# A change to a kernel

A Trainium2 kernel in Tile. Each change is traced through the code before it is run; then its result is given, and at the end why.

## The inputs

From the reference program:

~~~python
D_MODEL = 1024
BATCH = 1
SEQ = 1024
DEPTH = 2
N_MIXERS = 2
CONV_EXPAND = 2
CONV_WIDTH = D_MODEL * CONV_EXPAND
CONV_K = 3
HEAD_DIM = 64
HEADS_PER_GROUP = D_MODEL // HEAD_DIM
DILATED_GROUPS = ((128, 1), (512, 4), (2048, 16))
N_GROUPS = len(DILATED_GROUPS)
ATTN_WIDTH = HEADS_PER_GROUP * HEAD_DIM
QKV_COLS = N_GROUPS * 3 * ATTN_WIDTH
BLOCK = 128
N_BUCKETS = 32
MAX_DISTANCE = 2048
EPS = 1e-6
N_CONV_LAYERS = (DEPTH + 1) // 2
N_ATTN_LAYERS = DEPTH // 2
kernel_name = "hybrid_shortconv_dilated_attn_trunk"
_drawn_inputs = setup_inputs
def setup_inputs(seed: int = 0) -> dict:
    key = jax.random.key(seed)
    ks = jax.random.split(key, 12)
    f32 = jnp.float32
    nc, na = N_CONV_LAYERS, N_ATTN_LAYERS
    x = jax.random.normal(ks[0], (BATCH, SEQ, D_MODEL), f32)
    conv_norm = 1.0 + 0.1 * jax.random.normal(ks[1], (nc, D_MODEL), f32)
    conv_w_in = jax.random.normal(ks[2], (nc, D_MODEL, 4 * CONV_WIDTH), f32) * D_MODEL ** -0.5
    conv_w = jax.random.normal(ks[3], (nc, CONV_K, CONV_WIDTH), f32) * CONV_K ** -0.5
    conv_w_out = jax.random.normal(ks[4], (nc, CONV_WIDTH, D_MODEL), f32) * CONV_WIDTH ** -0.5
    attn_norm = 1.0 + 0.1 * jax.random.normal(ks[5], (na, D_MODEL), f32)
    attn_w_in = jax.random.normal(ks[6], (na, D_MODEL, QKV_COLS + ATTN_WIDTH), f32) * D_MODEL ** -0.5
    attn_q_gain = 1.0 + 0.1 * jax.random.normal(ks[7], (na, N_GROUPS, HEAD_DIM), f32)
    attn_k_gain = 1.0 + 0.1 * jax.random.normal(ks[8], (na, N_GROUPS, HEAD_DIM), f32)
    attn_w_out = jax.random.normal(ks[9], (na, ATTN_WIDTH, D_MODEL), f32) * ATTN_WIDTH ** -0.5
    rel_bias = 0.5 * jax.random.normal(ks[10], (N_BUCKETS, N_GROUPS * HEADS_PER_GROUP), f32)
    return {"x": x, "conv_norm": conv_norm, "conv_w_in": conv_w_in, "conv_w": conv_w,
            "conv_w_out": conv_w_out, "attn_norm": attn_norm, "attn_w_in": attn_w_in,
            "attn_q_gain": attn_q_gain, "attn_k_gain": attn_k_gain, "attn_w_out": attn_w_out,
            "rel_bias": rel_bias}
def setup_inputs(seed=0):
    import zlib
    import numpy as np
    out = dict(_drawn_inputs(seed))
    spreads = {}
    factors = {'attn_norm': 4.017, 'attn_q_gain': 8.0, 'attn_k_gain': 8.0}
    for name, (base, spread) in spreads.items():
        noise = np.random.default_rng([zlib.crc32(name.encode()), seed]).standard_normal(out[name].shape)
        drawn = base * np.exp(spread * noise) if base else spread * noise
        out[name] = __import__('jax').numpy.asarray(drawn.astype(out[name].dtype))
    for name, factor in factors.items():
        out[name] = (out[name] * factor).astype(out[name].dtype)
    return out
~~~

## The kernel

This version passes the check below. Parts that the changes do not touch are left out, as marked.

~~~python
import math
from contextlib import ExitStack
import numpy as np
import concourse.bass as bass
import concourse.tile as tile
from concourse import mybir
from concourse._compat import with_exitstack
F32 = mybir.dt.float32
F32R = mybir.dt.float32r
I32 = mybir.dt.int32
AF = mybir.ActivationFunctionType
OP = mybir.AluOpType
AX = mybir.AxisListType
PSUM = bass.MemoryType.PSUM
DRAM = bass.MemoryType.DRAM
P = 128
D = 1024
S = 1024
KT = D // P
HALF = 512
PAD = 64
E = 2048
NE = E // P
H = 16
HP = H // 2
G = 3
EPS = 1e-6
NEG = -1.0e30
@with_exitstack
def trunk(ctx: ExitStack, tc: tile.TileContext, a, out):
    nc = tc.nc
    consts = ctx.enter_context(tc.tile_pool(name="consts", bufs=1))
    dram = ctx.enter_context(tc.tile_pool(name="dram", bufs=1, space=DRAM))
    even = ctx.enter_context(tc.tile_pool(name="even", bufs=1, side="right"))
    nc.gpsimd.memset(even.tile([P, 8], F32, name="even"), 0.0)
    later = []
    def const(name, shape):
        t = consts.tile(shape, F32, name=name)
        later.append((t, name))
        return t
    def load_consts():
        for t, name in later:
            nc.sync.dma_start(t, a[name])
    def raw_row(src):
        raw = wp.tile([P, 1024], F32, name="wraw", tag="wraw", bufs=2)
        nc.sync.dma_start(raw, src)
        return raw
    def rsqrt(pool, src, n, name, y=None):
        if y is None:
            y = pool.tile([P, n], F32, name=name, tag=name)
        t = pool.tile([P, n], F32, name=name + "t", tag=name + "t")
        nc.vector.tensor_scalar(y.bitcast(I32), src.bitcast(I32), -0.5, 1597463007.0, op0=OP.mult, op1=OP.add)
        for _ in range(3):
            nc.vector.tensor_tensor(t, y, y, op=OP.mult)
            nc.vector.scalar_tensor_tensor(t, t, -0.5, src, op0=OP.mult, op1=OP.mult)
            nc.vector.scalar_tensor_tensor(y, t, 1.5, y, op0=OP.add, op1=OP.mult)
        return y
    g1 = consts.tile([P, KT], F32, name="conv_norm")
# ... lines 59 to 64 left out
    ng1 = consts.tile([P, KT], F32, name="ng1")
    ng2 = consts.tile([P, KT], F32, name="ng2")
    nc.vector.tensor_scalar(ng1, g1, -1.0, None, op0=OP.mult)
    ones = consts.tile([P, 1], F32, name="ones")
    nc.gpsimd.memset(ones, 1.0)
    ms2 = consts.tile([P, 8], F32, name="ms2")
    rtok = consts.tile([P, 8], F32, name="rtok")
    er2 = consts.tile([P, 32], F32, name="er2")
    sqacc = consts.tile([P, S], F32, name="sqacc")
    def mean_square(pool, acc, ps, n, view):
        for j in range(n):
            nc.tensor.matmul(ps[:, j:j + 1], view(acc, j), ones, start=True, stop=True)
    def stats(hf, pool, tmp):
        h4 = slice(4 * hf, 4 * hf + 4)
        ps = pool.tile([P, HALF], F32, name="st", tag="st")
        mean_square(tmp, sqacc, ps, 4, lambda t, j: t[:, hf * HALF + j * P:hf * HALF + (j + 1) * P])
        nc.vector.tensor_scalar(ms2[:, h4], ps[:, :4], 1.0 / D, EPS, op0=OP.mult, op1=OP.add)
        rsqrt(tmp, ms2[:, h4], 4, "rt", rtok[:, h4])
    def spread(hf, src, pool):
        cs = slice(hf * HALF, hf * HALF + HALF)
        pb = pool.tile([P, HALF], F32, name="st", tag="st")
        for j in range(4):
            b = hf * 4 + j
            nc.tensor.transpose(pb[:, j * P:(j + 1) * P], src[:, b:b + 1].to_broadcast([P, P]), ident)
        if src is rtok:
            nc.scalar.activation(R1[:, cs], pb, AF.Copy)
# ... lines 91 to 96 left out
    x1d = dram.tile([KT, P, S], F32, name="x1d")
    vecd = dram.tile([G, H, 512], F32, name="vecd")
    sk0 = dram.tile([H, P * 385], F32, name="sk0")
    sk1 = dram.tile([H, P * 385], F32, name="sk1")
    sk2 = dram.tile([H, P * 257], F32, name="sk2")
    qkd = dram.tile([HP, G, 2, P, S], F32, name="qkd")
    vd = dram.tile([HP, G, 2, P, HALF], F32, name="vd")
    zd = dram.tile([HP, P, S], F32, name="zd")
    nld = dram.tile([HP, S, 2, 4], F32, name="nld")
    fd = dram.tile([HP, G, 2, S], F32, name="fd")
    ydc = dram.tile([2, NE, P, HALF], F32, name="ydc")
    def half(hf):
        return slice(hf * HALF, hf * HALF + HALF)
    def blk(t, g, b):
        if g == 0:
            return t[:, b * P:(b + 1) * P]
        if g == 1:
            return t.rearrange("p (n s c) -> p c n s", n=2, c=4)[:, b // 2, b % 2]
        return t.rearrange("p (i r) -> p r i", r=8)[:, b]
    with tc.tile_pool(name="wq", bufs=1) as wq, tc.tile_pool(name="sle", bufs=1) as sle, \
            tc.tile_pool(name="sl", bufs=1) as sl, \
            tc.tile_pool(name="fp", bufs=1, side="right") as fp, \
            tc.tile_pool(name="pp", bufs=3, space=PSUM) as pp, tc.tile_pool(name="cps", bufs=4, space=PSUM) as cps, tc.tile_pool(name="cst", bufs=1, space=PSUM) as cst:
        R2 = sqacc
        B, X = {}, {}
        def block(slot):
            pool = sle if slot in "ef" else sl
            return pool.tile([P, 4, 2, HALF], F32R, name="blk" + slot, tag="blk" + slot)
        def ftile():
            t = fp.tile([P, HALF], F32, name="f", tag="f", bufs=12)
            return t
        def gtile():
            t = cp.tile([P, HALF], F32, name="g", tag="g", bufs=3)
            return t
        def raw_w(src, parts=1):
            t = wq.tile([P, 1024], F32, name="wr", tag="wr", bufs=2)
            for c in range(parts):
                cs = slice(c * 1024 // parts, (c + 1) * 1024 // parts)
                nc.sync.dma_start(t[:, cs], src[:, cs])
            return t
        def split_w(src):
            t = wq.tile([P, 2, HALF], F32R, name="ws", tag="ws", bufs=8)
            nc.scalar.activation(t[:, 0], src, AF.Copy)
            nc.vector.tensor_tensor(t[:, 1], src, t[:, 0].bitcast(F32), op=OP.subtract)
            return t
        def load_x(hf):
            for kt in range(KT):
# ... lines 144 to 147 left out
                if hf == kt == 0:
                    r0 = raw_w(a["conv_w_in"][0, 0], 2)
                hi, lo = (B[kt // 4, hf][:, kt % 4, i] for i in range(2))
                nc.scalar.activation(hi, xt, AF.Copy, scale=g1[:, kt:kt + 1])
                nc.vector.scalar_tensor_tensor(lo, xt, g1[:, kt:kt + 1], hi.bitcast(F32), op0=OP.mult,
                                               op1=OP.subtract)
                if hf == kt == 0:
# ... lines 155 to 159 left out
        def square(hf, kt):
            cs = slice(hf * HALF, hf * HALF + HALF)
            xt = X[hf, kt]
            if kt == 0:
                nc.scalar.activation(sqacc[:, cs], xt, AF.Square)
            else:
                nc.scalar.activation(xt, xt, AF.Square)
                nc.vector.tensor_tensor(sqacc[:, cs], sqacc[:, cs], xt, op=OP.add)
        def mixed(T):
            def x_tile(hf, kt):
                t = ftile()
                nc.sync.dma_start(t, a["x"][hf, kt])
                return t
            def put(n, i, t):
                if i == 0:
                    T[n] = block(" dcef"[n])
                nc.scalar.activation(T[n][:, i, 0], t, AF.Copy)
                nc.vector.tensor_tensor(T[n][:, i, 1], t, T[n][:, i, 0].bitcast(F32), op=OP.subtract)
# ... lines 178 to 194 left out
        def row_stats(hf):
            cs = slice(hf * HALF, hf * HALF + HALF)
            ps = cst.tile([P, HALF], F32, name="st", tag="st")
            mean_square(cp, sqacc, ps, 4, lambda t, j: t[:, hf * HALF + j * P:hf * HALF + (j + 1) * P])
            ms = cp.tile([P, 4], F32, name="ms", tag="ms")
            nc.vector.tensor_scalar(ms, ps[:, :4], 1.0 / D, EPS, op0=OP.mult, op1=OP.add)
            rts[hf] = rsqrt(cp, ms, 4, "rt")
        def row_spread(hf):
            cs = slice(hf * HALF, hf * HALF + HALF)
            rt = rts[hf]
            pb = cst.tile([P, HALF], F32, name="st", tag="st")
            for j in range(4):
                nc.tensor.transpose(pb[:, j * P:(j + 1) * P], rt[:, j:j + 1].to_broadcast([P, P]), ident)
            nc.scalar.activation(R[:, cs], pb, AF.Copy)
            nc.scalar.activation(R2[:, cs], R[:, cs], AF.Square)
        def tables(v):
# ... lines 211 to 215 left out
            def use():
                pv = cst.tile([P, HALF], F32, name="st", tag="st")
                nc.tensor.matmul(pv[:H], rel[:, v * H:(v + 1) * H], oh, start=True, stop=True)
                vs = ftile()[:H]
                nc.scalar.activation(vs, pv[:H], AF.Copy)
                nc.gpsimd.dma_start(vecd[v], vs)
            return use
        def skew(v, h0):
            sk, w = ((sk0, 384), (sk1, 384), (sk2, 256))[v]
            tc.keep_in_program_order(
                nc.gpsimd.dma_start(sk[h0:h0 + 4].rearrange("h (i m) -> i h m", m=w + 1)[:, :, :w],
                                    vecd[v, h0:h0 + 4][None, :, :w].to_broadcast([P, 4, w])))
        def prepare(s1_, s2_):
# ... lines 229 to 231 left out
            def mix(x, y, op):
                t = wq.tile([P, HALF], F32, name="sr", tag="sr", bufs=3)
                nc.gpsimd.tensor_tensor(t, x, y, op=op)
                return t
# ... lines 236 to 253 left out
        def product(ps, w, b, new, end):
            for k in range(4):
                ws = slice(k * P, k * P + P)
                nc.tensor.matmul(ps, w[:, 0, ws], b[:, k, 0], start=new and k == 0, stop=False,
                                 skip_group_check=not new)
                nc.tensor.matmul(ps, w[:, 0, ws], b[:, k, 1], start=False, stop=False, skip_group_check=not new)
                nc.tensor.matmul(ps, w[:, 1, ws], b[:, k, 0], start=False, stop=end and k == 3,
                                 skip_group_check=not new)
        def copied(ps):
            t = ftile()
            nc.scalar.activation(t, ps, AF.Copy)
            return t
        def added(ps, m):
            nc.vector.tensor_tensor(m, ps, m, op=OP.add)
            return m
        def strassen(sources, pair, between, made):
# ... lines 270 to 272 left out
            for n in range(len(sources)):
                now = pair(n, w[n])
                nxt = prepare(*sources[n + 1]) if n + 1 < len(sources) else iter(())
                for at, (name, who) in enumerate(((1, now), (2, now), (4, last), (6, now), (5, now), (3, last), (7, now))):
                    if who is not None:
                        who[name]()
                    between(n, at)
                    got = next(nxt, None)
                    if got is not None and len(w) == n + 1:
                        w.append(got)
                last = now
            last[4]()
            last[3]()
        with tc.tile_pool(name="rp", bufs=1, side="right") as rp, tc.tile_pool(name="cp", bufs=2, side="right") as cp, \
                tc.manual_schedule(engines={mybir.EngineType.PE}):
            R = rp.tile([P, S], F32, name="R")
            rel = cp.tile([33, G * H], F32, name="rel", tag="rel", bufs=1)
            VB, US, TS, SZ = {}, {}, {}, {}
            def vb_of(e):
                if e not in VB:
                    VB[e] = cp.tile([P, 2 + S], F32, name="vb", tag="vb")
                    nc.gpsimd.memset(VB[e][:, 0:2], 0.0)
                return VB[e]
            def gate_z(e, hf, z):
                nc.scalar.activation(z, z, AF.Silu)
                nc.gpsimd.tensor_tensor(z, z, R[:, half(hf)], op=OP.mult)
                SZ[e, hf] = z
            def taps(e, hf):
                t = gtile()
                o, vb = hf * HALF, VB[e]
                nc.scalar.activation(t, vb[:, o:o + HALF], AF.Copy, scale=cw[:, e, 0:1])
                nc.vector.scalar_tensor_tensor(t, vb[:, o + 1:o + 1 + HALF], cw[:, e, 1:2], t, op0=OP.mult, op1=OP.add)
                nc.vector.scalar_tensor_tensor(t, vb[:, o + 2:o + 2 + HALF], cw[:, e, 2:3], t, op0=OP.mult, op1=OP.add)
                TS[e, hf] = t
            def close(e, hf, b):
                t = TS[e, hf]
                nc.vector.tensor_tensor(t, b, t, op=OP.mult)
                nc.gpsimd.tensor_tensor(t, t, SZ[e, hf], op=OP.mult)
                nc.gpsimd.dma_start(ydc[hf, e], t)
            W = {}
            def products(k, hf, pool=cps):
                ps = pool.tile([P, HALF], F32, name="pp", tag="pp")
                for kt in range(KT):
                    w, b = W[k][kt // 4], B[kt // 4, hf]
                    ws = slice(kt % 4 * P, kt % 4 * P + P)
                    nc.tensor.matmul(ps, w[:, 0, ws], b[:, kt % 4, 0], start=(kt == 0), stop=False)
                    nc.tensor.matmul(ps, w[:, 0, ws], b[:, kt % 4, 1], start=False, stop=False)
                    nc.tensor.matmul(ps, w[:, 1, ws], b[:, kt % 4, 0], start=False, stop=(kt == KT - 1))
                return ps
            def evac(e, k, hf, ps):
# ... lines 323 to 335 left out
            def plain_w(e, k, parts):
                r = raw_w(a["conv_w_in"][e, k], parts)
                W[k] = [split_w(r[:, :HALF]), split_w(r[:, HALF:])]
            with tc.manual_schedule(engines={mybir.EngineType.Activation}):
                ps, T = {}, {}
                mix = mixed(T)
# ... lines 342 to 374 left out
            def pair(n, w):
                e, pr = pairs[n]
                v = {}
                def p1():
                    v["x"] = pp.tile([P, HALF], F32, name="pp", tag="pp")
                    product(v["x"], w[1], B[0, 0], True, True)
                    v["m1"] = copied(v["x"])
                def p2():
                    z = cps.tile([P, HALF], F32, name="pp", tag="pp")
                    product(z, w[2], B[1, 0], True, True)
                    c11 = added(z, v["m1"])
                    if pr == 0:
                        nc.gpsimd.tensor_tensor(c11, c11, R2[:, half(0)], op=OP.mult)
                        US[e, 0] = c11
                    else:
                        nc.gpsimd.tensor_tensor(c11, c11, R[:, half(0)], op=OP.mult)
                        gate_z(e, 0, c11)
                def p6():
                    product(v["x"], w[6], T[2], False, True)
                    v["u2"] = copied(v["x"])
                def p5():
                    v["z"] = cps.tile([P, HALF], F32, name="pp", tag="pp")
                    product(v["z"], w[5], T[1], True, True)
                def p7():
                    product(v["x"], w[7], T[3], False, True)
                    v["c22"] = added(v["z"], copied(v["x"]))
                def p4():
                    product(v["x"], w[4], T[4], False, True)
                    if pr == 0:
                        nc.vector.tensor_tensor(vb_of(e)[:, 2:2 + HALF], v["x"], US[e, 0], op=OP.mult)
                        taps(e, 0)
                    else:
                        close(e, 0, v["x"])
                def p3():
                    product(v["z"], w[3], B[1, 1], False, True)
                    c12 = added(v["z"], v["u2"])
                    if pr == 0:
                        nc.gpsimd.tensor_tensor(c12, c12, R2[:, half(1)], op=OP.mult)
                        nc.vector.tensor_tensor(vb_of(e)[:, 2 + HALF:2 + S], v["c22"], c12, op=OP.mult)
                        taps(e, 1)
                    else:
                        nc.gpsimd.tensor_tensor(c12, c12, R[:, half(1)], op=OP.mult)
                        gate_z(e, 1, c12)
                        close(e, 1, v["c22"])
                return {1: p1, 2: p2, 3: p3, 4: p4, 5: p5, 6: p6, 7: p7}
            use = {}
            def between(n, at):
                e, pr = pairs[n]
                if at or pr:
                    return
                if 3 <= e < 6:
                    use.pop(e - 3)()
                if 2 <= e < 5:
                    use[e - 2] = tables(e - 2)
                if e >= 4:
                    skew((e - 4) // 4, 4 * ((e - 4) % 4))
            strassen([[a["conv_w_in"][e, 2 * pr + i] for i in range(2)] for e, pr in pairs], pair, between,
                     lambda: next(mix))
        with tc.tile_pool(name="ev", bufs=1, side="right", reuse_waits="tile") as ev, tc.tile_pool(name="xb", bufs=1, side="right", reuse_waits="tile") as xb, \
                tc.tile_pool(name="sm", bufs=2, side="right", reuse_waits="tile") as sm, \
                tc.manual_schedule(engines={mybir.EngineType.PE}):
            nc.gpsimd.memset(ev.tile([P, PAD], F32, name="even2", tag="even2"), 0.0)
            nc.vector.tensor_scalar(ng2, g2, -1.0, None, op0=OP.mult)
            Y, part = {}, {}
            def parts_of(dst, i, src, scale=None):
                hi, lo = dst[:, i, 0], dst[:, i, 1]
                if scale is None:
                    nc.scalar.activation(hi, src, AF.Copy)
                    nc.vector.tensor_tensor(lo, src, hi.bitcast(F32), op=OP.subtract)
                else:
                    nc.scalar.activation(hi, src, AF.Copy, scale=scale)
                    nc.vector.scalar_tensor_tensor(lo, src, scale, hi.bitcast(F32), op0=OP.mult, op1=OP.subtract)
            def load_y(hf, q):
                Y[hf, q] = block(("abcd", "gabc")[hf][q])
                for i in range(4):
                    y = ftile()
                    nc.sync.dma_start(y, ydc[hf, 4 * q + i])
                    parts_of(Y[hf, q], i, y)
            def out_w(dt, c):
                r = raw_w(a["conv_w_out"][dt, c], 2)
                return [split_w(r[:, :HALF]), split_w(r[:, HALF:])]
            def x1_tile(hf, kt):
                t = ftile()
                nc.sync.dma_start(t, x1d[kt, :, half(hf)])
                return t
            B, T, V1, V3 = {}, {}, {}, {}
            WO, ps = {}, {}
            def chunk(hf, dt, q):
                if q == 0:
                    ps[dt] = pp.tile([P, HALF], F32, name="pp", tag="pp")
                w, b = WO[dt, q // 2][q % 2], Y[hf, q]
                for k in range(4):
                    ws = slice(k * P, k * P + P)
                    nc.tensor.matmul(ps[dt], w[:, 0, ws], b[:, k, 0], start=(q == k == 0), stop=False)
                    nc.tensor.matmul(ps[dt], w[:, 0, ws], b[:, k, 1], start=False, stop=False)
                    nc.tensor.matmul(ps[dt], w[:, 1, ws], b[:, k, 0], start=False, stop=(q == k == 3))
            def row(hf, dt):
                cs = half(hf)
# ... lines 473 to 489 left out
                else:
                    if i == 0:
                        T[2] = xb.tile([P, 4, 2, HALF], F32R, name="xb", tag="xb")
# ... lines 493 to 503 left out
            def next_half(q):
                if q == 0:
                    load_y(1, 0)
                    for dt in order[:2]:
                        WO[dt, 0] = out_w(dt, 0)
                else:
                    load_y(1, q)
# ... lines 511 to 516 left out
            for hf in range(2):
                for dt in order[:2]:
                    WO[dt, 1] = out_w(dt, 1)
                for q in range(4):
                    for dt in order[:2]:
                        chunk(hf, dt, q)
                for n, dt in enumerate(order):
                    if n > 1:
                        for c in range(2):
# ... lines 526 to 546 left out
            def sources(p):
                if p[0] == "qk":
                    return [a["wqk"][p[1], p[2], i] for i in range(2)]
                if p[0] == "v":
                    return [a["wv"][units[p[1] + i]] for i in range(2)]
                return [a["wz"][p[1] + i] for i in range(2)]
            space = {}
            outs = [0]
            def spare():
                if not space:
                    space["t"] = block("c").rearrange("p a b c -> p (a b c)").bitcast(F32)
                return space["t"]
            def out_tile():
                outs[0] += 1
                o = 2 * S + outs[0] % 4 * HALF
                return spare()[:, o:o + HALF]
            due = {}
            def pair(n, w):
# ... lines 565 to 567 left out
                def got(col, hf, t, ps=None):
                    cs = half(hf)
                    if kind == "qk":
                        if ps is not None:
                            t = copied(ps)
                        u[col, hf] = t
                        if "st" not in u:
                            u["st"] = sm.tile([P, 2, 32], F32, name="st", tag="st")
                        sq = ftile()
                        nc.scalar.activation(sq, t, AF.Square)
                        nc.vector.tensor_reduce(out=u["st"][:, col, hf * 16:(hf + 1) * 16],
                                                in_=sq.rearrange("p (c q) -> p c q", q=32), op=OP.add, axis=AX.X,
                                                apply_transpose=True)
                    elif kind == "v":
                        vt = spare()[:, col * S + hf * HALF:col * S + hf * HALF + HALF]
                        if ps is not None:
                            nc.vector.tensor_tensor(vt, ps, R1[:, cs], op=OP.mult)
                        else:
                            nc.gpsimd.tensor_tensor(vt, t, R1[:, cs], op=OP.mult)
                    else:
                        if ps is not None:
                            t = ftile()
                            nc.vector.tensor_tensor(t, ps, R1[:, cs], op=OP.mult)
# ... lines 591 to 594 left out
                def norm():
                    pst = cst.tile([P, HALF], F32, name="st", tag="st")
                    nc.tensor.matmul(pst[:, :64], swap, u["st"].rearrange("p w c -> p (w c)"), start=True, stop=True)
                    ag = sm.tile([P, 2, 32], F32, name="ag", tag="ag", bufs=1)
                    nc.vector.scalar_tensor_tensor(ag, pst[:, :64].rearrange("p (w c) -> p w c", w=2), 8.0 / 64,
# ... lines 600 to 619 left out
                def turn(col, q):
                    hp, g = units[p[1] + col]
                    vt = spare()[:, col * S:col * S + S]
                    if q:
                        pv = cps.tile([P, 4, P], F32, name="pp", tag="pp")
                    else:
                        pv = cst.tile([P, 4, P], F32, name="st", tag="st")
                    for i in range(4):
                        nc.tensor.transpose(pv[:, i], blk(vt, g, 4 * q + i), ident)
                    o = ftile()
                    if q:
# ... lines 631 to 639 left out
                def p1():
                    v["x"] = pp.tile([P, HALF], F32, name="pp", tag="pp")
                    product(v["x"], w[1], B[0, 0], True, True)
                    v["m1"] = copied(v["x"])
                def p2():
                    z = cps.tile([P, HALF], F32, name="pp", tag="pp")
                    product(z, w[2], B[1, 0], True, True)
                    got(0, 0, added(z, v["m1"]))
                def p6():
                    product(v["x"], w[6], T[2], False, True)
                    v["u2"] = copied(v["x"])
                def p5():
                    v["z"] = cps.tile([P, HALF], F32, name="pp", tag="pp")
                    product(v["z"], w[5], T[1], True, True)
                def p7():
                    product(v["x"], w[7], T[3], False, True)
                    got(1, 1, added(v["z"], copied(v["x"])))
                def p4():
                    product(v["x"], w[4], T[4], False, True)
                    got(1, 0, None, v["x"])
                def p3():
                    product(v["z"], w[3], B[1, 1], False, True)
                    got(0, 1, added(v["z"], v["u2"]))
                return {1: p1, 2: p2, 3: p3, 4: p4, 5: p5, 6: p6, 7: p7}
            def between(n, at):
                if 7 * n + at in rest:
                    for f, i in rest[7 * n + at]:
                        f(i)
                if n == 1 and at == 0:
                    stats(1, cst, sm)
                elif n == 1 and at == 4:
                    spread(1, rtok, cst)
                elif n == 1 and at == 6:
                    spread(1, ms2, cst)
                for f in due.pop((n, at), ()):
                    f()
            def third(i):
                if i == 0:
                    T[3] = block("g")
                parts_of(T[3], i, V3[i])
            def fourth(i):
                if i == 0:
                    T[4] = block("a")
                t, kt = x1_tile(0, i + 4), i + 4
                nc.vector.scalar_tensor_tensor(t, t, g2[:, kt:kt + 1], V1[i], op0=OP.mult, op1=OP.subtract)
                parts_of(T[4], i, t)
            def lower(i):
                if i == 0:
                    B[1, 1] = block("b")
                parts_of(B[1, 1], i, x1_tile(1, i + 4), g2[:, i + 4:i + 5])
            rest = {0: [(third, 0), (third, 1)], 1: [(third, 2)], 2: [(third, 3)], 3: [(fourth, 0), (fourth, 1)],
                    4: [(fourth, 2)], 5: [(fourth, 3), (lower, 0)], 6: [(lower, 1), (lower, 2)], 7: [(lower, 3)]}
            strassen([sources(p) for p in pairs], pair, between, lambda: None)
            for n in range(len(pairs), len(pairs) + 2):
                for at in range(7):
                    for f in due.pop((n, at), ()):
                        f()
    wp = ctx.enter_context(tc.tile_pool(name="wp", bufs=4, reuse_waits="tile"))
    with tc.tile_pool(name="sp", bufs=3, space=PSUM) as sp, tc.tile_pool(name="ptp", bufs=2, space=PSUM) as ptp, \
            tc.tile_pool(name="opp", bufs=2, space=PSUM) as opp, tc.tile_pool(name="pp1", bufs=1, space=PSUM) as pp1, \
            tc.tile_pool(name="fbp", bufs=2, reuse_waits="tile") as fbp, \
            tc.tile_pool(name="ap", bufs=2, reuse_waits="tile") as ap, \
            tc.tile_pool(name="sm", bufs=2, reuse_waits="tile") as sm, \
            tc.manual_schedule(engines={getattr(mybir.EngineType, e)
                                        for e in ("PE", "DVE", "Activation", "Pool", "SP")}):
        def parts_tile():
            t = ap.tile([P, 2, S], F32R, name="y2", tag="y2", bufs=7)
            return t
        QK, VS, SZ, y2, part = {}, {}, {}, {}, {}
        acc = [ap.tile([P, S], F32, name="acc", tag=f"acc{dt}", bufs=1) for dt in range(KT)]
        def loads(hp, g):
            QK[hp, g] = [ap.tile([P, S], F32, name="qk", tag="qk", bufs=6) for _ in range(2)]
            for i in range(2):
                nc.sync.dma_start(QK[hp, g][i], qkd[hp, g, i])
            if g == 2:
                SZ[hp] = ap.tile([P, S], F32, name="sz", tag="sz", bufs=2)
                nc.sync.dma_start(SZ[hp], zd[hp])
        def load_v(hp, g):
            VS[hp, g] = ap.tile([P, 8, P], F32, name="V", tag="V", bufs=3)
            for q in range(2):
                nc.sync.dma_start(VS[hp, g][:, 4 * q:4 * q + 4].rearrange("p a b -> p (a b)"), vd[hp, g, q])
        O = {}
        flip = [0]
        def copy(dst, src, s):
            flip[0] += 1
            if s == 0 and flip[0] % 4 == 1:
                nc.vector.tensor_copy(dst, src)
            else:
                nc.scalar.activation(dst, src, AF.Copy)
        def attention(hp, g):
            u = {}
            lo, up = slice(0, 64), slice(64, 128)
            def prefetch():
                bt = []
                n = 128 if g == 2 else 256
                sk, w = ((sk0, 384), (sk1, 384), (sk2, 256))[g]
                for s in range(2):
                    b0 = ap.tile([P, 256], F32, name="bt", tag="bt", bufs=6)
                    nc.sync.dma_start(b0[:, :n], sk[2 * hp + s, 127:127 + P * w]
                                        .rearrange("(i m) -> i m", m=w)[:, :n])
                    bt.append(b0)
                u["bt"] = bt
            def begin():
                u["nl"] = sm.tile([P, 8, 4], F32, name="nl", tag="nl", bufs=3)
            def nml(j, s):
                return u["nl"][:, j, s:s + 1], u["nl"][:, j, 2 + s:3 + s]
            def make(js, first):
                c, xs, pts = [], [], []
                def A():
                    if first:
                        begin()
                    q, k = QK[hp, g]
                    ps = [sp.tile([P, 4, P], F32, name="ps", tag="ps") for _ in range(2)]
                    todo = []
                    for n, j in enumerate(js):
                        alone = g == 2 or (j == 0 if g == 0 else j < 4)
                        x0, nk = (n if g == 2 else 2 * n), 1 if alone else 2
                        b = 2 * (j % 4) + j // 4 if g == 1 else j
                        vb = [b] if alone else [b - 1, b]
                        kv = slice(vb[0] * P, (b + 1) * P)
                        for s, hs in enumerate((lo, up)):
                            out_ = ps[s][:, x0:x0 + nk].rearrange("p a b -> p (a b)")
                            nc.tensor.matmul(out_, q[hs, b * P:(b + 1) * P], k[hs, kv], start=True, stop=True)
                        todo.append((x0, nk, j, slice(0 if nk == 2 or g == 2 else 128, 256 if nk == 2 or g < 2 else 128)))
                        c.extend((x0 + i, j, vb[i], i == 0, i == nk - 1) for i in range(nk))
                    for s in range(2):
                        xs.append(ap.tile([P, 4, P], F32, name="xs", tag="xs", bufs=6))
                        for x0, nk, j, bs in todo:
                            nm, L = nml(j, s)
                            x = xs[s][:, x0:x0 + nk].rearrange("p a b -> p (a b)")
                            nc.vector.tensor_tensor_reduce(out=x, in0=ps[s][:, x0:x0 + nk].rearrange("p a b -> p (a b)"),
                                                           in1=u["bt"][s][:, bs], op0=OP.add, op1=OP.min, scale=-1.0,
                                                           scalar=3e38, accum_out=nm)
                            nc.scalar.activation(x, x, AF.Exp, bias=nm, scale=-1.0, accum_out=L)
                def B():
                    n = len(c)
                    for s in range(2):
                        pt = ptp.tile([P, 4, P], F32, name="pt", tag="pt")
                        for i in range(n):
                            nc.tensor.transpose(pt[:, i], xs[s][:, c[i][0]], ident)
                        pts.append(ap.tile([P, 4, P], F32, name="pts", tag="pts", bufs=6))
                        copy(pts[s][:, :n], pt[:, :n], s)
                def C():
                    for q in ((0, 1) if g == 2 else (js[0] // 4,)):
                        if js[0] == 0 or (g < 2 and js[0] == 4):
                            u["po", q] = opp.tile([P, HALF], F32, name="po", tag="po")
                    V = VS[hp, g]
                    for i, (x, j, vb, f, l) in enumerate(c):
                        for s, hs in enumerate((lo, up)):
                            if g == 2:
                                for q in range(2):
                                    nc.tensor.matmul(u["po", q][hs].rearrange("p (i r) -> p r i", r=8)[:, j],
                                                     V[:, vb, hs], pts[s][:, i, q * 64:q * 64 + 64], start=f, stop=l)
                                continue
                            po = u["po", j // 4][hs]
                            po = po.rearrange("p (s c) -> p c s", c=4) if g == 1 else \
                                po.rearrange("p (b t) -> p b t", b=4)
                            nc.tensor.matmul(po[:, j % 4], V[:, vb, hs], pts[s][:, i], start=f, stop=l)
                    if js[-1] == 7 or (g < 2 and js[-1] == 3):
                        for q in ((0, 1) if g == 2 else (js[0] // 4,)):
                            finish(q)
                return [A, B, C]
            def finish(q):
                if q == 0:
                    O[hp, g] = ap.tile([P, S], F32, name="o", tag="o", bufs=5)
                nc.vector.tensor_copy(O[hp, g][:, half(q)], u["po", q])
            def store():
                if g == 2:
                    u["ml"] = sm.tile([P, 8, 2, 4], F32, name="ml", tag="ml", bufs=1)
                    nc.gpsimd.dma_start(u["ml"], nld[hp].rearrange("(i r) g e -> i r g e", r=8))
                elif g == 0:
                    nc.gpsimd.dma_start(nld[hp, :, 0].rearrange("(b t) e -> t b e", b=8), u["nl"])
                else:
                    for n in range(2):
                        nc.gpsimd.dma_start(nld[hp, :, 1].rearrange("(n s c) e -> n s c e", n=2, c=4)[n],
                                            u["nl"][:, 4 * n:4 * n + 4])
            def weights():
                ml = u["ml"]
                nm = u["nl"][:, :, 0:2]
                f = sm.tile([P, 8, 3, 2], F32, name="f", tag="f", bufs=1)
                mx = sm.tile([P, 8, 1, 2], F32, name="mx", tag="mx", bufs=1)
                nc.vector.tensor_tensor(mx[:, :, 0], ml[:, :, 0, 0:2], ml[:, :, 1, 0:2], op=OP.min)
                nc.vector.tensor_tensor(mx[:, :, 0], mx[:, :, 0], nm, op=OP.min)
                nc.vector.tensor_tensor(f[:, :, 0:2], mx.to_broadcast([P, 8, 2, 2]), ml[:, :, :, 0:2], op=OP.subtract)
                nc.vector.tensor_tensor(f[:, :, 2], mx[:, :, 0], nm, op=OP.subtract)
                nc.scalar.activation(f, f, AF.Exp)
                u["f"] = f, mx
            def shares():
                ml = u["ml"]
                L = u["nl"][:, :, 2:4]
                f, mx = u["f"]
                den = sm.tile([P, 8, 3, 2], F32, name="den", tag="den", bufs=1)
                fo = u["fo"] = sm.tile([P, 3, 2, 8], F32, name="fo", tag="fo", bufs=1)
                nc.vector.tensor_tensor(den[:, :, 0:2], f[:, :, 0:2], ml[:, :, :, 2:4], op=OP.mult)
                nc.vector.tensor_tensor(den[:, :, 2], f[:, :, 2], L, op=OP.mult)
                nc.vector.tensor_tensor(den[:, :, 0], den[:, :, 0], den[:, :, 1], op=OP.add)
                nc.vector.tensor_tensor(mx[:, :, 0], den[:, :, 0], den[:, :, 2], op=OP.add)
                nc.vector.reciprocal(mx, mx)
                nc.vector.tensor_tensor(fo.rearrange("p w s r -> p r w s"), f, mx.to_broadcast([P, 8, 3, 2]), op=OP.mult)
            def store_shares():
                nc.gpsimd.dma_start(fd[hp].rearrange("w s (i r) -> i w s r", r=8), u["fo"])
            def spread(w):
                fb = u["fb", w] = fbp.tile([P, S], F32, name="fb", tag="fb") if w else sqacc
                for s, hs in enumerate((lo, up)):
                    nc.gpsimd.dma_start(fb[hs], fd[hp, w, s][None, :].to_broadcast([64, S]))
            def scale(w):
                nc.vector.tensor_tensor(O[hp, w], O[hp, w], u["fb", w], op=OP.mult)
            def add(w):
                nc.gpsimd.tensor_tensor(O[hp, 1], O[hp, 1], O[hp, w], op=OP.add)
            def gate():
                nc.vector.tensor_tensor(SZ[hp], O[hp, 1], SZ[hp], op=OP.mult)
            def high():
                y2[hp] = parts_tile()
                nc.scalar.activation(y2[hp][:, 0], SZ[hp], AF.Copy)
            def low():
                nc.vector.tensor_tensor(y2[hp][:, 1], SZ[hp], y2[hp][:, 0].bitcast(F32), op=OP.subtract)
            def wide():
                for w in (2, 1, 0):
                    t = u["wide", w] = ap.tile([P, S], F32, name="qk", tag="qk", bufs=6)
                    t = t.rearrange("p (r s d) -> p r s d", r=8, s=2)
                    src = u["fo"][:, w].rearrange("p s r -> p r s")[:, :, :, None].to_broadcast([P, 8, 2, 64])
                    if w == 1:
                        nc.scalar.activation(t, src, AF.Copy)
                    else:
                        nc.vector.tensor_copy(t, src)
            def spread_last(hf):
                hs = slice(64 * hf, 64 * hf + 64)
                for w in (2, 1, 0):
                    fb = u["fb", w] = sp.tile([P, 4, P], F32, name="ps", tag="ps").rearrange("p a b -> p (a b)")
                    for r in range(8):
                        nc.tensor.transpose(fb.rearrange("p (i r) -> p r i", r=8)[:, r],
                                            u["wide", w][hs, r * P:r * P + P], ident[hs, hs])
            def last(hf, i):
                h, z = half(hf), SZ[hp][:, half(hf)]
                if i == 0:
                    for w in (2, 1, 0):
                        nc.vector.tensor_tensor(O[hp, w][:, h], O[hp, w][:, h], u["fb", w], op=OP.mult)
                elif i == 1:
                    for w in (2, 0):
                        nc.vector.tensor_tensor(O[hp, 1][:, h], O[hp, 1][:, h], O[hp, w][:, h], op=OP.add)
                    nc.vector.tensor_tensor(z, O[hp, 1][:, h], z, op=OP.mult)
                    if hf == 0:
                        y2[hp] = [ap.tile([P, S], F32R, name="qk", tag="qk", bufs=6) for _ in range(2)]
                    nc.scalar.activation(y2[hp][0][:, h], z, AF.Copy)
                else:
                    nc.vector.tensor_tensor(y2[hp][1][:, h], z, y2[hp][0][:, h].bitcast(F32), op=OP.subtract)
            steps = []
            for q in range(2):
                for js in ([[4 * q, 4 * q + 1, 4 * q + 2, 4 * q + 3]] if g == 2 else
                           [[4 * q, 4 * q + 1], [4 * q + 2, 4 * q + 3]]):
                    st = make(js, not steps)
                    steps.append({lag: [f] for lag, f in zip((0, LB, LC), st)})
            end = steps[-1]
            end.setdefault(0 if g == 2 else 1, []).append(store)
            if g == 2:
                if hp == HP - 1:
                    steps[-2][3] = steps[-2].pop(LC)
                    end[3] = end.pop(LC)
                    todo = [(2, shares), (2, wide), (3, lambda: spread_last(0)), (3, lambda: last(0, 0)),
                            (3, lambda: last(0, 1))]
                    ending.update(turn=end.pop(LB)[0], weights=weights, spread=spread_last, last=last)
                else:
                    todo = [(LB, weights), (3, shares), (3, store_shares), (3, lambda: spread(2)),
                            (3, lambda: spread(1)), (3, lambda: spread(0)), (8, lambda: scale(2)),
                            (9, lambda: scale(1)), (9, lambda: add(2)), (10, lambda: scale(0)),
                            (10, lambda: add(0)), (12, gate), (12, high), (13, low)]
                for lag, f in todo:
                    end.setdefault(lag, []).append(f)
            return steps, prefetch
        LB, LC = 2, 4
        LD = 13
        W, ending = {}, {}
        def dense(ps, kts, dt, hf, first, last):
            ws, cs = slice(dt * P, dt * P + P), half(hf)
            for kt in kts:
                whi, wlo = W[kt][:, 0], W[kt][:, 1]
                hi, lo = y2[kt] if kt == HP - 1 else (y2[kt][:, 0], y2[kt][:, 1])
                nc.tensor.matmul(ps, whi[:, ws], hi[:, cs], start=first and kt == kts[0], stop=False)
                nc.tensor.matmul(ps, whi[:, ws], lo[:, cs], start=False, stop=False)
                nc.tensor.matmul(ps, wlo[:, ws], hi[:, cs], start=False, stop=last and kt == kts[-1])
        raws = {}
        def fetch(kt):
            raws[kt] = raw_row(a["wo"][kt])
        def split(kt):
            W[kt] = parts_tile()
            nc.scalar.activation(W[kt][:, 0], raws[kt], AF.Copy)
        def split_low(kt):
            nc.vector.tensor_tensor(W[kt][:, 1], raws[kt], W[kt][:, 0].bitcast(F32), op=OP.subtract)
        def residual(dt, hf):
            nc.sync.dma_start(acc[dt][:, half(hf)], x1d[dt, :, half(hf)])
        def bank(name):
            if name in ("pd", "po"):
                return (pp1 if name == "pd" else opp).tile([P, HALF], F32, name=name, tag=name)
            pool = sp if name == "ps" else ptp
            return pool.tile([P, 4, P], F32, name=name, tag=name).rearrange("p a b -> p (a b)")
        sums = []
        def some(kts, dt, hf, name):
            ps = bank(name)
            dense(ps, kts, dt, hf, True, True)
            sums.append((ps, acc[dt][:, half(hf)]))
        def add_sums():
            while sums:
                ps, x = sums.pop(0)
                nc.vector.tensor_tensor(x, ps, x, op=OP.add)
        steps, at = [], {}
        for un in units:
            st, prefetch = attention(*un)
            at[un] = len(steps), prefetch
            steps += st
        begins, extra = {}, {}
        for un, (k, prefetch) in at.items():
            begins.setdefault(max(-1, k - 6), []).extend([prefetch, lambda un=un: loads(*un)])
        tiles = [(dt, hf) for hf in range(2) for dt in range(KT)]
        def when(k, f, *x):
            begins.setdefault(k, []).append(lambda: f(*x))
        for un, (k, prefetch) in at.items():
            when(max(0, k - 2), load_v, *un)
        for i, (dt, hf) in enumerate(tiles):
            when(6 + 2 * i, residual, dt, hf)
        for r in range(3):
            k0 = at[2 * r + 2, 0][0] + LD
            k = k0
            for i, (dt, hf) in enumerate(tiles):
                late = k >= len(steps)
                name = "pd" if not late else (("pd", "ps"), ("pd", "ps"), ("pd", "pt"), ("pt", "pd"))[
                    min(k - len(steps), 3)][i % 2]
                if i >= 14:
                    name = "po"
                extra.setdefault(k, []).append(lambda r=r, dt=dt, hf=hf, name=name:
                                               some((2 * r, 2 * r + 1), dt, hf, name))
                k += (i % 2 if i < 13 else 0) if late else 1
        for kt in range(KT):
            k = at[kt // 2 * 2 + 2, 0][0] + LD - 4 + kt % 2 if kt < 6 else len(steps) - 5 + kt % 2
            when(k - 4 - kt % 2, fetch, kt)
            when(k, split, kt)
            when(k + 1, split_low, kt)
        when(len(steps), ending["turn"])
        when(len(steps), ending["weights"])
        for f in begins.pop(-1):
            f()
        k = 0
# ... lines 981 to 990 left out
        def close(ps, dt, hf):
            x = acc[dt][:, half(hf)]
            nc.vector.tensor_tensor(x, ps, x, op=OP.add)
            nc.sync.dma_start(out[dt, :, half(hf)], x)
# ... lines 995 to 997 left out
        for dt, hf, ps in first:
            dense(ps, (6,), dt, hf, True, False)
        ending["spread"](1)
        last(1, 0)
        last(0, 2)
        for dt, hf, ps in first:
            dense(ps, (7,), dt, hf, False, True)
        last(1, 1)
        for dt, hf, ps in first[:2]:
            close(ps, dt, hf)
        last(1, 2)
        for dt, hf, ps in first[2:]:
            close(ps, dt, hf)
        for i, (dt, hf) in enumerate(tiles[5:]):
            ps = bank(("ps", "ps", "ps", "pt", "pt", "po", "po", "pd", "ps", "ps", "ps")[i])
            dense(ps, (6, 7), dt, hf, True, True)
            close(ps, dt, hf)
def t5_bucket(dist):
    d = np.maximum(dist, 1).astype(np.float32)
    large = 16 + (np.log(d / np.float32(16)) / np.float32(math.log(2048 / 16)) * np.float32(16)).astype(np.int32)
    return np.where(dist < 16, dist, np.minimum(large, 31))
def onehots():
    oh = np.zeros((G, 33, 512), np.float32)
    m = np.arange(512)
    n = 127 - m
    for v, (step, dil, ok) in enumerate([
            (255 - m, 1, m < 383),
            (255 - m, 4, m < 383),
            (n // 2, 16, (m < 255) & (n % 2 == 0))]):
        ok = ok & (step >= 0) & (step <= 128)
        row = np.where(ok, t5_bucket(np.clip(step, 0, 128) * dil), 32)
        oh[v, row, m] = 1.0
    return oh
def blocks(w, kt, n):
    k, c = w.shape
    return np.ascontiguousarray(w.reshape(k // (kt * P), kt, P, c // n, n).transpose(3, 0, 2, 1, 4)
                                .reshape(c // n, k // (kt * P), P, kt * n))
def kernel(x, conv_norm, conv_w_in, conv_w, conv_w_out, attn_norm, attn_w_in, attn_q_gain, attn_k_gain, attn_w_out,
           rel_bias):
    import concourse.bacc as bacc
    from concourse.bass_utils import run_bass_kernel_spmd
    f = np.ascontiguousarray
# ... lines 1040 to 1047 left out
    arrays = {
# ... lines 1049 to 1058 left out
        "gain": f(np.tile(np.stack([np.asarray(attn_q_gain)[0], np.asarray(attn_k_gain)[0]], 1), (1, 1, 2))
# ... lines 1060 to 1066 left out
    args = {n: nc.dram_tensor(f"in_{n}", v.shape, mybir.dt.from_np(v.dtype), kind="ExternalInput").ap()
            for n, v in arrays.items()}
    o = nc.dram_tensor("out_x", (KT, P, S), F32, kind="ExternalOutput").ap()
    with tile.TileContext(nc, schedule_with_timeline_sim=True) as tc:
        trunk(tc, args, o)
    r = run_bass_kernel_spmd(nc, [{f"in_{n}": v for n, v in arrays.items()}], core_ids=[0])
    return f(r.results[0]["out_x"].reshape(D, S).T).reshape(1, S, D)
~~~

## The check

Each version is built for the chip and then run in the instruction-level simulator with its race detector on. The run must end, and the outputs must be finite and agree with the reference within bounds. A version can fail by a data race, a semaphore race, a deadlock, NaN or inf, wrong values, a read of memory that it has not written, or a refusal by the build. The simulator fills memory that was never written with NaN and refuses most reads of bytes that still belong to an earlier tile. Tile gives a tile its slot at its first write; tiles of one tag take their slots in the order in which the code first writes them, while other ready work may be reordered; a deadlock over slots is found when the kernel is built.

## Change 1, to the kernel above

~~~diff
--- before.py
+++ after.py
@@ -759,7 +759,16 @@
                         kv = slice(vb[0] * P, (b + 1) * P)
                         for s, hs in enumerate((lo, up)):
                             out_ = ps[s][:, x0:x0 + nk].rearrange("p a b -> p (a b)")
-                            nc.tensor.matmul(out_, q[hs, b * P:(b + 1) * P], k[hs, kv], start=True, stop=True)
+                            if alone:
+                                nc.tensor.matmul(out_, q[hs, b * P:(b + 1) * P], k[hs, kv], start=True, stop=True)
+                        if not alone:
+                            for h in range(2):
+                                for s, hs in enumerate((lo, up)):
+                                    nc.tensor.matmul(ps[s][64 * h:64 * h + 64, x0:x0 + 2].rearrange("p a b -> p (a b)")
+                                                     [:, 64 * h:64 * h + 192],
+                                                     q[hs, b * P + 64 * h:b * P + 64 * h + 64],
+                                                     k[hs, kv.start + 64 * h:kv.start + 64 * h + 192],
+                                                     start=True, stop=True)
                         todo.append((x0, nk, j, slice(0 if nk == 2 or g == 2 else 128, 256 if nk == 2 or g < 2 else 128)))
                         c.extend((x0 + i, j, vb[i], i == 0, i == nk - 1) for i in range(nk))
                     for s in range(2):
~~~

### Trace

1. The diff has one hunk, inside `make(...).A`.
   - The old full-width score matmul now runs only `if alone`.
   - For `not alone`, four matmuls (h in 0,1; s in 0,1) write 64-partition by 192-column rectangles of `ps[s]`, tag "ps", pool `sp`, bufs=3, one 2 KiB bank each.
   - New slices of `q` and `k` feed them. `todo`, `c`, the bias slice and the vector read keep their lines. No tag, pool or semaphore is added.

2. Shapes by hand, g=0, js=[0,1]. j=0: alone, x0=0, nk=1, written 128 x 128 as before. j=1: n=1, x0=2, nk=2, b=1, vb=[0,1], kv=0..255.
   - h=0: out partitions 0..63, columns 0..191 of the 256-wide view; `q` columns 128..191; `k` columns 0..191.
   - h=1: out partitions 64..127, columns 64..255; `q` columns 192..255; `k` columns 64..255.
   - Last trip, js=[6,7], j=7: b=7, kv=768..1023, and h=1 reads `k` 832..1023. All bounds hold.
   - g=1, j=4: b=2*0+1=1, the same pattern.

3. Are the operands legal? Stationary [64 partitions, 64 columns], moving [64, 192], output at partition 0 or 64. The Trainium skill's TensorE page takes the row tile from where the SBUF operands start and the column tile from the output's start, at 0/32/64/96; here both are 0 or 64. The output is 192 fp32, inside one bank. Legal.

4. Do two row tiles meet in one bank? s=0 uses `lo` and writes only `ps[0]`; s=1 uses `up` and writes only `ps[1]`. These are two live tiles, hence two banks. Within `ps[0]` both h matmuls sit on row tile 0 with column tiles 0 and 64. No conflict follows.

5. Does a second start=True destroy results? The Trainium skill's PSUM page says `first_mm` clears bits over the bank and written quadrants, not data. Every group is a single matmul with stop=True, so nothing accumulates later. Columns of j=0, or of the other pair in the bank, survive.

6. Are the skipped scores ones the mask kills? The skew stores row i at pitch w+1 and reads it at pitch w from 127, so position c of row i gives m = 127 - i + c and step = 255 - m = 128 + i - c. `ok` needs 0 <= step <= 128, so c runs from i to i+128. Rows 0..63 need c in 0..191; rows 64..127 need 64..255. The rectangles cover every allowed pair, so the arithmetic intent is sound: skipped cells would carry the masked bias.

7. Who reads the skipped cells? The unchanged line is `in0=ps[s][:, x0:x0 + nk].rearrange("p a b -> p (a b)")` with nk=2, over all 128 partitions and 256 columns. The `todo` slice for nk=2 is 0..256. So VectorE reads partitions 0..63 at columns 192..255 and partitions 64..127 at columns 0..63.

8. Who writes those cells in this tile? For j=1 of g=0 the tile is fresh: `ps = [sp.tile(...) for _ in range(2)]`. Writes to columns 256..511 of the bank come only from the two h matmuls. The cells at partitions 0..63, bank columns 448..511, and partitions 64..127, bank columns 256..319, get no write. j=0 covers only bank columns 0..127. No memset of `ps` stands in the code.

9. Could a later block fill them? js=[2,3] makes new tiles with x0=0 and x0=2, each with the same two holes per pair. No other matmul in `A` touches them, and reads follow in the same call. The hole occurs for every non-alone j of g=0 and g=1; g=2 is always alone and untouched.

10. Does the masked bias save the read? On stale finite data the sum with the masked bias would be harmless. The check, however, refuses bytes still belonging to an earlier tile. The preceding phase used pp=3, cps=4 and cst=1 banks, all eight, so `sp`'s banks held earlier tiles. Were any cell never written, it would hold NaN, and the bias add would not cure it. Either way the access is of bytes this tile never wrote.

11. Ordering: the vector read still depends on the matmuls that write the tile, and the PE order keeps the h matmuls ahead of it. No new wait is added or lost, so no race or deadlock competes.

12. Weighing: operands, banks, bits and mask coverage all close. The one fault is certain on every schedule: the full 128 x 256 reduction reads two 64 x 64 corners of `ps[s]` that no matmul wrote. The forecast is a refused read of unwritten or earlier-tile PSUM at the first non-alone block; a NaN report is the lesser alternative.

Verdict before the run: it reads memory that it has not written, or goes out of bounds (chance of passing: 4 in 100).

### Result

The version read memory that it had not written, or went out of bounds.

~~~text
RuntimeError: Attempt to read data for psum tensor ps_13393 (id: 322) accessed memory that's potentially conflicting with
  - pp_12987 (line 641, id: 311)
~~~

## Trying a fix

Steps 7 to 10 hold. `ps_13393` (id 322) is the score tile read by `tensor_tensor_reduce`; its unwritten corners still belong to `pp_12987` (line 641, id 311). The repair tried here gives both corners a finite value on VectorE before the read, leaving the smaller matmuls intact.

~~~diff
--- before.py
+++ after.py
@@ -777,4 +777,8 @@
                             nm, L = nml(j, s)
                             x = xs[s][:, x0:x0 + nk].rearrange("p a b -> p (a b)")
+                            if nk == 2:
+                                for h in range(2):
+                                    nc.vector.memset(ps[s][64 * h:64 * h + 64, x0 + 1 - h,
+                                                           64 - 64 * h:128 - 64 * h], 0.0)
                             nc.vector.tensor_tensor_reduce(out=x, in0=ps[s][:, x0:x0 + nk].rearrange("p a b -> p (a b)"),
                                                            in1=u["bt"][s][:, bs], op0=OP.add, op1=OP.min, scale=-1.0,
~~~

The memsets fill columns 192 to 255 for partitions 0 to 63 and columns 0 to 63 for partitions 64 to 127, so all 256 columns are written. The masked bias then sets those scores, and their exponentials vanish. Both memsets follow the matmuls and precede the read, with no new tile or bank. The remaining risks are a refusal of the PSUM memset and a fault in the 64-wide matmuls that the first error hid; both look small. Chance of passing: 88 in 100.

The patched version passed the check.

The run confirms that giving both corners a value before the read is enough, and that the hidden risks named in the forecast did not appear; the patched version was not run on a chip. The patch cures the fault and keeps all four smaller matmuls. It adds VectorE work: two memsets per head and two-block j. That the bias there is masked rests partly on left-out lines. Reading only the written columns would be another way to mend it, with the corners of `xs` set to zero.

## Why change 1 failed

The deciding rule is the check's refusal of bytes still belonging to an earlier tile: each cell that VectorE reads in a fresh tile needs a write through that tile. In the kernel before the change, one 256-column matmul over all 128 partitions wrote every cell read.

By the code, the corners lie outside the allowed band and take row 32 of the table. Its value, presumably `NEG`, is filled in left-out lines. With -1.0e30, a finite stale score vanishes and its exponential is zero, so likely only the checker objects; not run on a chip.

The trace in hindsight. The forecast was right. Step 8 decided it by finding the corners no matmul writes, once step 7 had shown the full-width read. Step 6's band, c from i to i+128, also holds, and the patched version relies on it: a corner set to 0.0 may be read only because the mask removes it. The result settles step 10's alternatives: the message names an earlier tile's bytes, not NaN. Step 12's place, "the first non-alone block", is not confirmed by the message. Step 10's masked bias depends on table lines left out.

To carry over. When a change narrows the region a matmul writes in a fresh PSUM tile, compare it cell by cell with the region the next engine reads. A mask applied after the read does not make unwritten bytes acceptable to this check.
